# A change to a kernel

A Trainium2 kernel in Tile. Each change is traced through the code before it is run; then its result is given, and at the end why.

## The inputs

From the reference program:

~~~python
D_MODEL = 1024
BATCH = 1
SEQ = 512
DEPTH = 1
CHUNK = 64
POOL_WIDTH = 1024
POOL_WINDOWS = (2, 4, 8, 16)
POOL_GROUPS = len(POOL_WINDOWS)
POOL_GROUP_WIDTH = POOL_WIDTH // POOL_GROUPS
HGRN_WIDTH = 1024
HGRN_EXPAND = 128
HGRN_HEADS = HGRN_WIDTH // HGRN_EXPAND
HGRN_HEAD_V = HGRN_WIDTH // HGRN_HEADS
MIX_WIDTH = POOL_WIDTH + HGRN_WIDTH
IN_WIDTH = 2 * POOL_WIDTH + 4 * HGRN_WIDTH
EPS = 1e-6
GRID_W = 64
CTX_LEN = 256
D_MIX = D_MODEL
C_CONV = D_MIX // 2
CONV_K = 31
N_HEADS = 8
QK_NOPE = 64
QK_ROPE = 32
V_DIM = 64
Q_LORA = 384
KV_LORA = 256
D_FF = 2816
FFN_K = 3
Q_BLOCK = 128
ROPE_THETA = 10000.0
LN_EPS = 1e-5
ALPHA = (2 * DEPTH) ** 0.25
BETA = (8 * DEPTH) ** -0.25
D_IN = 2 * C_CONV + Q_LORA + KV_LORA + QK_ROPE
SOFTMAX_SCALE = (QK_NOPE + QK_ROPE) ** -0.5
_drawn_inputs = setup_inputs
def setup_inputs(seed=0):
    out = dict(first_inputs(seed))
    for name, value in second_inputs(seed + 1).items():
        if name != "x":
            out[name + "_2"] = value
    return out
def setup_inputs(seed=0):
    import zlib
    import numpy as np
    out = dict(_drawn_inputs(seed))
    spreads = {}
    factors = {'ada_b': 4.357,
     'pool_scale': 5.366,
     'hgrn_norm_w': 4.186,
     'norm_post_w': 3.524,
     'ctx_2': 7.958,
     'b_ada_2': 3.485,
     'conv_dw_b_2': 8.0,
     'conv_ln_g_2': 7.4,
     'conv_ln_b_2': 40.026,
     'q_norm_g_2': 8.0,
     'kv_norm_g_2': 8.0,
     'b_o_2': 5.389,
     'ln1_b_2': 2.683,
     'ffn_dw_b_2': 8.0,
     'b_down_2': 5.698,
     'ln2_b_2': 2.823}
    for name, (base, spread) in spreads.items():
        noise = np.random.default_rng([zlib.crc32(name.encode()), seed]).standard_normal(out[name].shape)
        drawn = base * np.exp(spread * noise) if base else spread * noise
        out[name] = __import__('jax').numpy.asarray(drawn.astype(out[name].dtype))
    for name, factor in factors.items():
        out[name] = (out[name] * factor).astype(out[name].dtype)
    return out
~~~

## The kernel

This version passes the check below. Parts that the changes do not touch are left out, as marked.

~~~python
import concourse.bass as bass
import concourse.tile as tile
from concourse import mybir
F32 = mybir.dt.float32
F32R = mybir.dt.float32r
U8 = mybir.dt.uint8
AF = mybir.ActivationFunctionType
ALU = mybir.AluOpType
AX = mybir.AxisListType
PSUM = bass.MemoryType.PSUM
S = 512
D = 1024
P = 128
KD = D // P
NT = S // P
HEADS = 8
CTX = 256
NCT = CTX // P
NKT = NCT + NT
QL = 384
KVL = 256
DFF = 2816
NFF = DFF // P
CONVK = 31
PADC = 16
VPW = 15 + S + 15
POOLW = (2, 4, 8, 16)
PADP = 16
EPS = 1e-6
LN_EPS = 1e-5
ALPHA = float(2.0 ** 0.25)
SM_SCALE = float(96.0 ** -0.5)
LEVELS = (1, 2, 4, 8, 16, 32, 64)
COLS = {}
def _cols(name, n, _at=[0]):
    COLS[name] = (_at[0], n)
    _at[0] += n
    return _at[0]
for _n, _k in (("c", 8), ("c2", 8), ("cc", 8), ("npw", 8), ("ab", 24), ("lbp", 8), ("hnw", 1),
               ("psc", 8), ("b2", 48), ("cw", 4 * CONVK), ("cb", 4), ("clg", 4), ("clb", 4),
               ("qg", 3), ("kg", 2), ("l1g", 8), ("l1b", 8), ("fw", 3 * 2 * NFF), ("fb", 2 * NFF)):
    NCOL = _cols(_n, _k)
ROWS = ("ab_gate", "npost", "b2_g1", "b2_g2", "b_o", "l1g", "l1b", "b_down", "l2g", "l2b")
class Kern:
    def __init__(self, tc, a):
        self.tc, self.nc, self.a = tc, tc.nc, a
        self.items, self.emitted, self.subs, self.taken = [], 0, [], 0
        self.LA = 2
        self.bg, self.turn, self.width = [], 0, 1
        self.spent, self.period = 0.0, 1.3
        self.slots, self.unfinished, self.age = {}, [], 99
    def stage(self, ap):
        n = ap.shape[-1]
        p = self.stages[self.emitted % len(self.stages)]
        st = p.tile([P, 2048], F32, tag="st", bufs=2, name=f"st{self.emitted}")
        self.nc.sync.dma_start(st[:, :n], ap)
        return st
    def add_w(self, ap, sub, where="ring"):
        self.items.append(("w", ap, sub, where))
    def add_fn(self, *fns):
        self.items += [("fn", fn) for fn in fns]
    def emit_next(self):
# ... lines 63 to 68 left out
        _, ap, sub, where = it
# ... lines 70 to 72 left out
        pool, tag, bufs = self.slots[where]
        for j in range(ap.shape[-1] // sub):
            hi = pool.tile([P, 1024], F32R, tag=tag, bufs=bufs, name=f"wh{i}_{j}")
            lo = pool.tile([P, 1024], F32R, tag=tag, bufs=bufs, name=f"wl{i}_{j}")
            self.split(hi[:, :sub], lo[:, :sub], st[:, j * sub:(j + 1) * sub])
            self.subs.append((hi, lo))
    def ahead(self, n):
        while len(self.subs) < self.taken + n and self.emitted < len(self.items):
            self.emit_next()
    def fns(self):
        while self.emitted < len(self.items) and self.items[self.emitted][0] == "fn":
            self.emit_next()
        self.finish()
    def w(self, la=None):
        self.ahead(1 + (self.LA if la is None else la))
        r = self.subs[self.taken]
        self.subs[self.taken] = None
        self.taken += 1
        return r
    def tick(self):
        if self.bg:
            g = self.bg[self.turn % min(self.width, len(self.bg))]
            self.turn += 1
            if next(g, self) is self:
                self.bg.remove(g)
    def drain(self, n=0):
        while len(self.bg) > n:
            self.tick()
    def pass_time(self, t):
        self.spent += t
        while self.spent >= self.period:
            self.spent -= self.period
            self.tick()
    def mm3(self, out, L, R, first, last):
        mm = self.nc.tensor.matmul
        mm(out, L[0], R[0], start=first, stop=False)
        mm(out, L[0], R[1], start=False, stop=False)
        mm(out, L[1], R[0], start=False, stop=last)
        self.pass_time(out.shape[-1] * (0.65 / 512))
    def ps(self, name):
        return self.p_ps.tile([P, 512], F32, tag="ps", name=name)
    def pz(self, name):
        return self.p_ps.tile([P, 512], F32, tag="z", name=name)
    def small(self, tag, name, n=1):
        return self.p_small.tile([P, n], F32, tag=tag, name=name)
    def col(self, name, i=0, n=1):
        o = COLS[name][0] + i
        return self.cols[:, o:o + n]
    def row(self, t, name, tag=None, bufs=1):
        if tag is not None:
            t = t.tile([P, D], F32, tag=tag, bufs=bufs, name=f"row_{name}")
        i = ROWS.index(name)
        self.nc.sync.dma_start(t, self.a["rows"][i:i + 1, :].to_broadcast([P, D]))
        return t
    def split(self, hi, lo, src):
        self.nc.scalar.activation(hi, src, AF.Copy)
        self.nc.vector.tensor_tensor(lo, src, hi.bitcast(F32), ALU.subtract)
    def rstd(self, out, ssq, scale, eps, n=1):
        self.nc.vector.tensor_scalar(out, ssq, scale, eps, ALU.mult, ALU.add)
        self.nc.gpsimd.tensor_tensor(out, out, self.mhalf[:, :n], ALU.pow)
    def bn(self, name):
        return self.small("bn", f"bn_{name}", 12)
    def ln_scale(self, name, st, n):
        mv = self.small("mv", f"mv_{name}", 2)
        self.nc.vector.bn_aggr(mv, st[:, :6 * n])
        rs = self.small("rs", f"rs_{name}")
        self.rstd(rs, mv[:, 1:2], 1.0, LN_EPS)
        return mv[:, 0:1], rs
    def ln_apply(self, name, dst, src, mean, rs):
        nm = self.small("nm", f"nm_{name}")
        self.nc.vector.tensor_scalar(nm, mean, rs, -1.0, ALU.mult, ALU.mult)
        self.nc.scalar.activation(dst, src, AF.Identity, bias=nm, scale=rs)
    def ln_apply2(self, name, t, mean, rs):
        self.nc.vector.tensor_scalar(t[:, :512], t[:, :512], mean, rs, ALU.subtract, ALU.mult)
        self.ln_apply(name, t[:, 512:], t[:, 512:], mean, rs)
    def stats(self, st, i, src):
        self.nc.vector.bn_stats(st[:, 6 * i:6 * i + 6], src)
    def ada_sum(self, name, ap, cvec):
        nc = self.nc
        st = self.stage(ap).rearrange("p (k n) -> p k n", k=KD)
        acc = [self.p_small.tile([P, 256], F32, tag="acc", bufs=3, name=f"acc_{name}_{ci}") for ci in range(len(cvec))]
        for ci, cv in enumerate(cvec):
            nc.vector.tensor_scalar(acc[ci], st[:, 0, :], self.cs[:, cv:cv + 1], None, ALU.mult)
        for k in range(1, KD):
            for ci, cv in enumerate(cvec):
                nc.vector.scalar_tensor_tensor(acc[ci], st[:, k, :], self.cs[:, cv + k:cv + k + 1], acc[ci], ALU.mult, ALU.add)
        return acc
    def finish(self, keep=0, age=0):
        u = self.unfinished
        while u and (sum(x[0] for x in u) > keep or u[0][1] <= self.emitted - age):
            u.pop(0)[2]()
    def ada_cols(self, name, ap, cvec, use):
        n = len(cvec)
        def fn():
            self.finish(3 - n, 99)
            acc = self.ada_sum(name, ap, cvec)
            def end():
                pt = self.ps(f"pc_{name}")
                for ci in range(n):
                    for j in range(2):
                        self.nc.tensor.matmul(pt[:, j * n + ci:j * n + ci + 1], acc[ci][:, j * P:(j + 1) * P], self.ones[:, 0:1], start=True, stop=True)
                for ci in range(n):
                    use(ci, pt[:, ci:ci + 1], pt[:, n + ci:n + ci + 1])
            self.unfinished.append((n, self.emitted, end))
        return fn
    def ada_pair(self, name, ap, use):
        nc = self.nc
        state = {}
        def half(h):
            st = self.stage(ap[h]).rearrange("p (k n) -> p k n", k=4)
            if h == 0:
                state["acc"] = self.p_f.tile([P, 512], F32, tag="accp", bufs=2, name=f"acc_{name}")
            acc = state["acc"]
            for kk in range(4):
                k = 4 * h + kk
                if k == 0:
                    nc.vector.tensor_scalar(acc, st[:, kk, :], self.cs[:, k:k + 1], None, ALU.mult)
                else:
                    nc.vector.scalar_tensor_tensor(acc, st[:, kk, :], self.cs[:, k:k + 1], acc, ALU.mult, ALU.add)
        def end():
            pt = self.ps(f"pc_{name}")
            for j in range(4):
                nc.tensor.matmul(pt[:, j:j + 1], state["acc"][:, j * P:(j + 1) * P], self.ones[:, 0:1], start=True, stop=True)
            use(pt)
        return [lambda: half(0), lambda: half(1)], end
    def ada_row(self, name, ap, cv, use):
        def fn():
            self.finish(2, 99)
            acc, = self.ada_sum(name, ap, (cv,))
            def end():
                pt = self.ps(f"pb_{name}")
                self.nc.tensor.matmul(pt[:, :256], self.ones, acc, start=True, stop=True)
                use(pt[:, :256])
            self.unfinished.append((1, self.emitted, end))
        return fn
    def build(self):
        tc, nc, a = self.tc, self.nc, self.a
        from contextlib import ExitStack
        def pool(name, stack, space=None, bufs=1):
            kw = {} if space is None else {"space": space}
            return stack.enter_context(tc.tile_pool(name=name, bufs=bufs, reuse_waits="tile", **kw))
        with ExitStack() as es:
# ... lines 215 to 221 left out
            with ExitStack() as s1:
                self.p_ps = pool("psA", s1, PSUM, 4)
                with ExitStack() as s2:
                    self.p_mix = pool("mix", s2)
                    self.slots["mix"] = (self.p_mix, "mx", 14)
                    self.mix = [None] * 16
                    with ExitStack() as s3:
                        self.p_f = pool("p0", s3)
                        self.stages = [self.p_stage, self.p_f]
                        z6 = self.start()
                    self.stages = [self.p_stage]
                    with ExitStack() as s3:
                        self.p_f = pool("p1", s3)
                        self.mixer(z6)
                    self.p_f = pool("p1o", s2)
                    self.slots["hx"] = (self.p_f, "hx", 4)
                    cn = self.phase_wout()
                s3 = es.enter_context(ExitStack())
                self.p_2 = pool("p2", s3)
                with ExitStack() as s4:
                    self.p_f = pool("p2i", s4)
                    self.phase2_in(cn)
            with ExitStack() as s1:
                self.p_ps = pool("psB", s1, PSUM, 2)
                self.p_ps2 = pool("psB2", s1, PSUM, 3)
                with ExitStack() as s4:
                    self.p_f = pool("p2a", s4)
                    self.attention()
            s3.close()
            self.p_ps = pool("psC", es, PSUM, 4)
            with ExitStack() as s4:
                self.p_f = pool("p3", s4)
                self.slots["wx"] = (self.p_f, "wx", 8)
                up = self.phase_wo()
            self.p_f = pool("p4", es)
            self.phase_ffn(up)
    def constants(self):
        nc, a, pc = self.nc, self.a, self.p_const
        self.cols = pc.tile([P, NCOL], F32, name="cols")
        nc.sync.dma_start(self.cols, a["cols"])
        self.ident = pc.tile([P, P], F32, name="ident")
        nc.sync.dma_start(self.ident, a["ident"])
        self.ones = pc.tile([P, P], F32, name="ones")
        nc.vector.memset(self.ones, 1.0)
        self.mhalf = pc.tile([P, 4], F32, name="mhalf")
        nc.vector.memset(self.mhalf, -0.5)
        self.mask = pc.tile([P, len(LEVELS), 256], U8, name="mask")
        self.rc = pc.tile([P, 4, 16], F32, name="rc")
        self.cosn = pc.tile([P, NT, 16], F32, name="cosn")
        self.sinn = pc.tile([P, NT, 16], F32, name="sinn")
        self.krs = pc.tile([P, NKT, 32], F32, name="krs")
        self.H = self.p_H.tile([P, KD, 2, S], F32R, name="H")
        self.g1 = self.p_H.tile([P, D], F32, name="g1")
        self.g2 = self.p_H.tile([P, D], F32, name="g2")
        self.scr = [[nc.dram_tensor(f"scr{i}_{m}", [P, D], F32, kind="Internal").ap() for m in range(NT)] for i in range(2)]
    def late_constants(self):
        nc, a = self.nc, self.a
        st = self.p_stage.tile([P, 2048], F32, tag="st", bufs=2, name="maskf")
        nc.sync.dma_start(st[:, :448], a["mask"])
        nc.gpsimd.tensor_copy(self.mask.rearrange("p l (c t) -> p l c t", c=NT),
                              st[:, :448].rearrange("p (l t) -> p l t", t=64)[:, :, None, :].to_broadcast([P, len(LEVELS), NT, 64]))
        nc.sync.dma_start(self.rc, a["rc"])
        nc.sync.dma_start(self.cosn, a["cosn"])
        nc.sync.dma_start(self.sinn, a["sinn"])
    def schedule(self):
        nc, a, pc = self.nc, self.a, self.p_const
        A = self.A = pc.tile([P, 8], F32, name="A")
        B = self.B = pc.tile([P, 8], F32, name="B")
        self.A1 = pc.tile([P, 2, 16], F32, name="A1")
        self.A3 = pc.tile([P, 16], F32, name="A3")
        b1 = pc.tile([P, 8], F32, name="b1")
        b21 = pc.tile([P, 16], F32, name="b21")
# ... lines 294 to 297 left out
        def use_ada1(j):
            def use(pt):
                for i in range(2):
                    k = 2 * j + i
                    nc.scalar.activation(A[:, k:k + 1], pt[:, 2 * i:2 * i + 1], AF.Identity, bias=b1[:, k:k + 1], scale=self.col("npw", k))
                    nc.scalar.activation(B[:, k:k + 1], pt[:, 2 * i + 1:2 * i + 2], AF.Identity, bias=self.col("ab", k))
            return use
        def use_sc1(k):
            def use(ci, sc, sh):
                ts(self.A1[:, ci, k:k + 1], sc, b21[:, k:k + 1], None, ALU.add)
                ts(self.A1[:, ci, 8 + k:9 + k], sh, self.col("b2", k), None, ALU.add)
            return use
        def use_sc2(k):
            def use(ci, sc, sh):
                t = self.small("t2", f"t2_{k}", 2)
                ts(t[:, 0:1], sc, b21[:, 8 + k:9 + k], None, ALU.add)
                ts(t[:, 1:2], sh, self.col("b2", 24 + k), None, ALU.add)
                nc.vector.tensor_tensor(self.A3[:, k:k + 1], t[:, 0:1], self.col("l1g", k), ALU.mult)
                nc.vector.scalar_tensor_tensor(self.A3[:, 8 + k:9 + k], t[:, 0:1], self.col("l1b", k), t[:, 1:2], ALU.mult, ALU.add)
            return use
        def use_gate(j):
            def use(pt):
                g = self.gw[:, j * 256:(j + 1) * 256]
                nc.vector.tensor_tensor(g, pt, g, ALU.add)
                nc.vector.tensor_tensor(g, g, self.row_np[:, j * 256:(j + 1) * 256], ALU.mult)
            return use
        def use_g(which, j):
            def use(pt):
                g = (self.g1 if which == 1 else self.g2)[:, j * 256:(j + 1) * 256]
                nc.vector.tensor_tensor(g, pt, g, ALU.add)
            return use
# ... lines 329 to 342 left out
        for j in range(3, 24):
            self.add_w(wi[j - 3], 1024)
            if fill:
                self.add_fn(fill.pop(0))
            if j >= 17 and j % 2 == 1:
                self.add_w(a["pool_w"][(j - 17) // 2], 512)
                self.add_fn(adg1[(j - 17) // 2])
        for j in range(8):
            self.add_w(a["w_out"][j], 1024, "ring" if j < 7 else "mix")
            if 1 <= j < 5:
                self.add_fn(adg[j - 1])
        self.add_w(a["w_kv2"][:, :1728], 864, "mix")
        self.add_w(a["w_kv2"][:, 1728:], 576)
        self.add_w(a["w_u2"][0], 1024)
        self.add_w(a["w_u2"][1], 1024)
        self.add_w(a["w_ukv"], 1024)
        for j in range(2):
            self.add_w(a["w_cq2"][j], 768)
        self.add_w(a["w_u2"][2], 1024)
        self.add_w(a["w_uq"][:, 0:1536], 768)
        self.add_w(a["w_uq"][:, 1536:2304], 768)
        self.add_w(a["w_u2"][3], 1024)
        self.adg2 = adg2
    def schedule2(self):
        a = self.a
        for j in range(4):
            self.add_w(a["w_o"][j], 1024, "ring" if j < 3 else "wx")
        for j in range(22):
            self.add_w(a["w_up"][j], 1024, "wx" if j < 1 else "ring")
            if 4 <= j < 8:
                self.add_fn(self.adg2[j - 4])
        for n in range(2):
            for j in range(6):
                u = a["w_down"][n * 6 + j]
                self.add_w(u if j < 5 else u[:, :1024], 1024)
    def start(self):
        nc, a, pc, pf, H = self.nc, self.a, self.p_const, self.p_f, self.H
        self.cs = pc.tile([P, 24], F32, name="cs")
        nc.scalar.activation(self.cs, self.col("c", 0, 24), AF.Sigmoid)
        nc.vector.tensor_tensor(self.cs, self.cs, self.col("c", 0, 24), ALU.mult)
        lb = self.lb = pc.tile([P, 8], F32, name="lb")
        oml = self.oml = pc.tile([P, 8], F32, name="oml")
        lt = pc.tile([P, 3, 8], F32, name="lt")
# ... lines 386 to 394 left out
        for m in range(NT):
            if m == 3:
                self.emit_next()
            t = pf.tile([P, D], F32, tag="x", bufs=4, name=f"x{m}")
# ... lines 399 to 402 left out
        ssq = pc.tile([P, 8], F32, name="ssq")
        for m in range(NT):
            for j in range(2):
                sq = pf.tile([P, S], F32, tag="sq", name=f"sq{m}_{j}")
# ... lines 407 to 417 left out
        def take_x(n):
            for k in range(len(xT), n):
                t = pf.tile([P, S], F32, tag="xT", bufs=8, name=f"xTs{k}")
                nc.scalar.activation(t, pts[k], AF.Copy)
                xT.append(t)
        for j in range(-1, 4):
            if j < 3:
                take_x(2)
                self.ad1_end[j + 1]()
                for k in (2 * j + 2, 2 * j + 3):
                    hf = pf.tile([P, S], F32, tag="hf", bufs=2, name=f"hf{k}")
# ... lines 429 to 443 left out
    def fi(self, name, n=S):
        return self.p_f.tile([P, PADP + S], F32, tag="fi", bufs=8, name=name)[:, :n]
    def fh(self, name, n=S):
        return self.p_f.tile([P, PADP + S], F32, tag="fh", bufs=8, name=name)[:, :n]
    def kq(self, name):
        return self.p_f.tile([P, S], F32, tag="kq", bufs=4, name=name)
    def ztile(self, name, psum=None):
        w, H = self.w(), self.H
        z = (psum or self.pz)(f"z_{name}")
        for k in range(KD):
            self.mm3(z, [t[:, k * P:(k + 1) * P] for t in w], (H[:, k, 0, :], H[:, k, 1, :]), k == 0, k == KD - 1)
        return z
    def zhalves(self, names):
        H = self.H
        ws = [self.w(0) for _ in names]
        zs = [self.pz(f"z_{n}") for n in names]
        def half(i, m):
            ms = slice(m * 256, (m + 1) * 256)
            for k in range(KD):
                self.mm3(zs[i][:, ms], [t[:, k * P:(k + 1) * P] for t in ws[i]], (H[:, k, 0, ms], H[:, k, 1, ms]), k == 0, k == KD - 1)
        return zs, half
    def take_f(self, h, z):
        f = self.fi(f"f{h}")
        self.nc.scalar.activation(f, z, AF.Sigmoid)
        self.nc.scalar.activation(f, f, AF.Identity, bias=self.lb[:, h:h + 1], scale=self.oml[:, h:h + 1])
        return f
    def take_q(self, h, z):
        q = self.fi(f"q{h}")
        self.nc.scalar.activation(q, z, AF.Copy)
        return q
    def take_g(self, name, z):
        g = self.fi(f"g{name}")
        self.nc.scalar.activation(g, z, AF.Sigmoid)
        self.nc.vector.tensor_tensor(g, z, g, ALU.mult)
        return g
    def put_mix(self, i, src):
        if i in (6, 7):
            hi, lo = self.H[:, i, 0, :], self.H[:, i, 1, :]
        else:
            t = self.p_mix.tile([P, 1024], F32R, tag="mx", bufs=14, name=f"mix{i}")
            hi, lo = t[:, :512], t[:, 512:]
        self.split(hi, lo, src)
        self.mix[i] = (hi, lo)
# ... lines 487 to 490 left out
        nc.scalar.activation(kr, f, AF.Copy, bias=1.0, scale=-1.0)
# ... lines 492 to 502 left out
        tv, to = f, 0
# ... lines 504 to 559 left out
    def mixer(self, z6):
        nc, pf, H = self.nc, self.p_f, self.H
        V = self.Vm = [pf.tile([P, D], F32, tag="V", bufs=NT, name=f"V{m}") for m in range(NT)]
        def vhalf(n):
            pts = [self.pz(f"v{n}_{m}") for m in range(NT)]
            for s in range(4):
                w = self.w()
                for m in range(NT):
                    for kk in range(2):
                        k = 2 * s + kk
                        self.mm3(pts[m], (H[:, k, 0, m * P:(m + 1) * P], H[:, k, 1, m * P:(m + 1) * P]),
                                 [t[:, kk * 512:(kk + 1) * 512] for t in w], k == 0, k == KD - 1)
            for m in range(NT):
                nc.scalar.activation(V[m][:, n * 512:(n + 1) * 512], pts[m], AF.Copy)
        def fqg(h):
            f = self.take_f(h, self.ztile(f"f{h}"))
            q = self.take_q(h, self.ztile(f"q{h}"))
            return self.head(h, f, q, self.take_g(f"h{h}", self.ztile(f"g{h}")))
# ... lines 578 to 590 left out
    def pool_branch(self):
        nc, pf = self.nc, self.p_f
        self.row(self.g1, "b2_g1")
        L = PADP + S
        for g in range(4):
# ... lines 596 to 606 left out
            for k in range(2):
# ... lines 608 to 617 left out
                dr = pf.tile([P, 2, S], F32R, tag="dr", name=f"dr{g}_{k}")
# ... lines 619 to 625 left out
    def to_H(self, name, ms, src, A, B, dst=None):
# ... lines 627 to 630 left out
        for b in range(KD // nk):
            pt = self.ps(f"tH_{name}{ms[0]}_{b}")
            hf = self.p_f.tile([P, S], F32, tag="hf", bufs=2, name=f"hf_{name}{ms[0]}_{b}")
# ... lines 634 to 649 left out
        def part(pt, w, s, m):
            for kk in range(2):
                k = 2 * s + kk
                self.mm3(pt, lhs(k, m), [t[:, kk * 512:(kk + 1) * 512] for t in w], k == 0, k == nk - 1)
# ... lines 654 to 671 left out
    def phase_wout(self):
        nc, a, pf, H = self.nc, self.a, self.p_f, self.H
        tt, stt = nc.vector.tensor_tensor, nc.vector.scalar_tensor_tensor
        gw = self.gw = pf.tile([P, D], F32, tag="gw", name="gw")
        self.row(gw, "ab_gate")
        self.row_np = self.row(pf, "npost", "rown")
        hc = [pf.tile([P, 2, 2, CTX], F32R, tag="hx", bufs=4, name=f"hc{k}") for k in range(4)]
        for i in range(NCT):
            t = pf.tile([P, D], F32, tag="cx", bufs=2, name=f"cx{i}")
# ... lines 681 to 686 left out
        ssy = self.p_const.tile([P, 2, NT], F32, name="ssy")
        def half0(left):
            out = []
            for m in range(NT):
                y = pf.tile([P, S], F32, tag="yl", bufs=4, name=f"yl{m}")
                nc.scalar.activation(y, left[m], AF.Square, accum_out=ssy[:, 0, m:m + 1])
                tt(y, left[m], gw[:, :512], ALU.mult)
                out.append(y)
            return out
        korder = list(range(8, 16)) + list(range(8))
        def lhs(k, m):
            return [t[:, m * P:(m + 1) * P] for t in self.mix[korder[k]]]
        ys = []
        def beside(m, i):
            if (m, i) == (3, 2):
                T([0, 1])
        def T(m):
            self.to_H("n", m, [ys[i] for i in m], self.A1[:, 0, 0:8], self.A1[:, 0, 8:16])
        for m, yl, yr in self.proj_N("wo1", lhs, 16, half0, 4, 3, beside):
            xt = pf.tile([P, D], F32, tag="cx", bufs=2, name=f"xr{m}")
            nc.sync.dma_start(xt, a["x"][m * P:(m + 1) * P, :])
            y = pf.tile([P, D], F32, tag="y", bufs=3, name=f"y{m}")
# ... lines 709 to 728 left out
        cn = [self.kv_norm("c", i, pc[i], i) for i in range(NCT)]
        def latent(m):
            pt = self.pz(f"ckl{m}")
            for k in range(KD):
                self.mm3(pt[:, :288], (H[:, k, 0, m * P:(m + 1) * P], H[:, k, 1, m * P:(m + 1) * P]),
                         [t[:, k % 3 * 288:k % 3 * 288 + 288] for t in wk[k // 3]], k == 0, k == KD - 1)
            cn.append(self.kv_norm("l", m, pt, NCT + m))
# ... lines 736 to 742 left out
    def kv_norm(self, name, i, pt, at):
        nc = self.nc
        ss = self.small("rs", f"ssk{name}{i}")
        t = self.p_f.tile([P, KVL], F32, tag="ck", bufs=4, name=f"cn{name}{i}")
        nc.scalar.activation(t, pt[:, :256], AF.Square, accum_out=ss)
        self.rstd(ss, ss, 1.0 / KVL, LN_EPS)
        nc.scalar.activation(t, pt[:, :256], AF.Copy, scale=ss)
        nc.vector.tensor_copy(self.krs[:, at, :], pt[:, 256:288])
        return t
    def kv_T(self, name, cn, out):
        for k in range(2):
            pT = self.ps(f"ckT{name}{k}")
            for i, t in enumerate(cn):
                self.nc.tensor.transpose(pT[:, i * P:(i + 1) * P], t[:, k * P:(k + 1) * P], self.ident)
            self.nc.scalar.activation(out[k], pT[:, :len(cn) * P], AF.Copy, scale=self.col("kg", k))
    def kv_proj(self, lhs):
        nc, pf = self.nc, self.p_f
        wk, wv = self.w(0), self.w()
        pend = None
        for i in range(NKT):
# ... lines 763 to 765 left out
            kn = pf.tile([P, HEADS, 96], F32, tag="kn", bufs=2, name=f"kn{i}")
# ... lines 767 to 775 left out
        return pend
    def heads_T(self, name, src, dst, c):
        nc = self.nc
        for g in range(2):
            pt = self.ps(f"hT_{name}_{g}")
            for h in range(4):
                nc.tensor.transpose(pt[:96, h * P:(h + 1) * P], src[:, 4 * g + h, :], self.ident)
            o = dst[:96, 4 * g:4 * g + 4, c * P:(c + 1) * P]
            nc.scalar.activation(o, pt[:96, :].rearrange("p (h t) -> p h t", h=4), AF.Copy)
    def rope(self, name, v, cos, sin, shape):
        ts = [self.p_f.tile([P] + shape, F32, tag="rp", bufs=4, name=f"rp{name}{i}") for i in range(4)]
        x1, x2 = v[:, :, 0:16], v[:, :, 16:32]
        tt = self.nc.gpsimd.tensor_tensor
        tt(ts[0], x1, cos, ALU.mult)
        tt(ts[1], x2, sin, ALU.mult)
        tt(ts[2], x2, cos, ALU.mult)
        tt(ts[3], x1, sin, ALU.mult)
        tt(x1, ts[0], ts[1], ALU.subtract)
        tt(x2, ts[2], ts[3], ALU.add)
    def gate(self, j, za, zg):
        nc, pf, p2 = self.nc, self.p_f, self.p_2
        vp = p2.tile([P, VPW], F32, tag="vp", bufs=4, name=f"vp{j}")
        nc.vector.memset(vp[:, 0:15], 0.0)
        nc.vector.memset(vp[:, 15 + S:], 0.0)
        sg = pf.tile([P, S], F32, tag="hf", bufs=2, name=f"usg{j}")
        nc.scalar.activation(sg, zg, AF.Sigmoid)
        nc.vector.tensor_tensor(vp[:, 15:15 + S], za, sg, ALU.mult)
        ca = p2.tile([P, S], F32, tag="ca", bufs=4, name=f"ca{j}")
        self.vp.append(vp)
        self.ca.append(ca)
        self.bg.append(self.conv(j, vp, ca))
    def conv(self, j, vp, ca):
        nc = self.nc
        o = j * CONVK
        nc.scalar.activation(ca, vp[:, 0:S], AF.Identity, bias=self.col("cb", j), scale=self.col("cw", o))
        for t in range(1, CONVK):
            nc.vector.scalar_tensor_tensor(ca, vp[:, t:t + S], self.col("cw", o + t), ca, ALU.mult, ALU.add)
            yield
    def conv_norm(self):
        nc, H = self.nc, self.H
        yn = []
        for m in range(NT):
            pt = self.ps(f"cvt{m}")
            for j in range(4):
                nc.tensor.transpose(pt[:, j * P:(j + 1) * P], self.ca[j][:, m * P:(m + 1) * P], self.ident)
            yield
            st = self.bn(f"cv{m}")
            self.stats(st, 0, pt)
            t = self.vp[m][:, :S]
            self.ln_apply(f"cv{m}", t, pt, *self.ln_scale(f"cv{m}", st, 1))
            yn.append(t)
            yield
        for j in range(4):
            pt = self.ps(f"cvb{j}")
            for m in range(NT):
                nc.tensor.transpose(pt[:, m * P:(m + 1) * P], yn[m][:, j * P:(j + 1) * P], self.ident)
            yield
            nc.scalar.activation(self.ca[j], pt, AF.Silu, bias=self.col("clb", j), scale=self.col("clg", j))
            self.split(H[:, j, 0, :], H[:, j, 1, :], self.ca[j])
            yield
    def phase2_in(self, cn):
        nc, a, pf, H, p2 = self.nc, self.a, self.p_f, self.H, self.p_2
        self.width, self.period, self.spent = 1, 0.85, 0.0
        self.KT = p2.tile([P, HEADS, NKT * P], F32, tag="KT", name="KT")
        self.V = [p2.tile([P, 512], F32, tag="V", bufs=NKT, name=f"Vk{i}") for i in range(NKT)]
        self.QT = p2.tile([P, HEADS, S], F32, tag="QT", name="QT")
        self.ca, self.vp = [], []
        za = self.ztile("ua0")
        self.gate(0, za, self.ztile("ug0"))
        za = self.ztile("ua1")
        ckc = pf.tile([P, 2, 512], F32R, tag="ckc", name="ckc")
        self.split(ckc[:, 0, :], ckc[:, 1, :], self.g2[:, :512])
        ckl = [pf.tile([P, 2, S], F32R, tag="ckl", bufs=2, name=f"cklT{k}") for k in range(2)]
        tf = [pf.tile([P, S], F32, tag="hf", bufs=2, name=f"ckf{k}") for k in range(2)]
        self.kv_T("l", cn, tf)
        for k in range(2):
            self.split(ckl[k][:, 0, :], ckl[k][:, 1, :], tf[k])
        self.rope("k", self.krs[:, NCT:, :], self.cosn, self.sinn, [NT, 16])
        self.gate(1, za, self.ztile("ug1"))
        def lhs(k, i):
            if i < NCT:
                return [ckc[:, s, k * CTX + i * P:k * CTX + (i + 1) * P] for s in range(2)]
            return [ckl[k][:, s, (i - NCT) * P:(i - NCT + 1) * P] for s in range(2)]
        pend = self.kv_proj(lhs)
        pts = [self.pz(f"cq{m}") for m in range(NT)]
        for s in range(4):
            w = self.w()
            for m in range(NT):
                for kk in range(2):
                    k = 2 * s + kk
                    self.mm3(pts[m][:, :QL], (H[:, k, 0, m * P:(m + 1) * P], H[:, k, 1, m * P:(m + 1) * P]),
                             [t[:, kk * QL:(kk + 1) * QL] for t in w], k == 0, k == KD - 1)
            if s == 0:
                self.heads_T(*pend)
        cq = []
        for m in range(NT):
            ss = self.small("rs", f"ssq{m}")
            t = pf.tile([P, QL], F32, tag="cn", bufs=4, name=f"cqn{m}")
            nc.scalar.activation(t, pts[m][:, :QL], AF.Square, accum_out=ss)
            self.rstd(ss, ss, 1.0 / QL, LN_EPS)
            nc.scalar.activation(t, pts[m][:, :QL], AF.Copy, scale=ss)
            cq.append(t)
        za = self.ztile("ua2")
        cqT = []
        for k in range(3):
            pT = self.ps(f"cqT{k}")
            for m in range(NT):
                nc.tensor.transpose(pT[:, m * P:(m + 1) * P], cq[m][:, k * P:(k + 1) * P], self.ident)
            tf = pf.tile([P, S], F32, tag="hf", bufs=2, name=f"cqf{k}")
            nc.scalar.activation(tf, pT, AF.Copy, scale=self.col("qg", k))
            t = pf.tile([P, 2, S], F32R, tag="cqT", bufs=3, name=f"cqTs{k}")
            self.split(t[:, 0, :], t[:, 1, :], tf)
            cqT.append(t)
        self.gate(2, za, self.ztile("ug2"))
        wq = [self.w(0) for _ in range(3)]
        pend = None
        for m in range(NT):
            qn = pf.tile([P, HEADS, 96], F32, tag="kn", bufs=2, name=f"qn{m}")
            for g in range(2):
                pq = self.pz(f"pq{m}_{g}")
                for k in range(3):
                    self.mm3(pq[:, :384], (cqT[k][:, 0, m * P:(m + 1) * P], cqT[k][:, 1, m * P:(m + 1) * P]),
                             [t[:, g * 384:(g + 1) * 384] for t in wq[k]], k == 0, k == 2)
                nc.scalar.activation(qn[:, 4 * g:4 * g + 4, :], pq[:, :384].rearrange("p (h d) -> p h d", h=4), AF.Copy)
            self.rope(f"q{m}", qn[:, :, 64:96], self.cosn[:, m:m + 1, :].to_broadcast([P, HEADS, 16]),
                      self.sinn[:, m:m + 1, :].to_broadcast([P, HEADS, 16]), [HEADS, 16])
            if pend is not None:
                self.heads_T(*pend)
            pend = (f"q{m}", qn, self.QT, m)
        self.heads_T(*pend)
    def attention(self):
        nc, a, pf, H = self.nc, self.a, self.p_f, self.H
        self.row(self.g2, "b2_g2")
        self.schedule2()
        def scores(h, i):
            s = self.p_ps2.tile([P, 1024], F32, tag="ps2", name=f"s{h}_{i}")[:, :768]
            q = self.QT[:96, h, i * P:(i + 1) * P]
            nc.tensor.matmul(s[:, 0:512], q, self.KT[:96, h, 0:512], start=True, stop=True)
            nc.tensor.matmul(s[:, 512:768], q, self.KT[:96, h, 512:768], start=True, stop=True)
            sm = self.small("sm", f"sm{h}_{i}", 4)
            nc.vector.tensor_reduce(sm[:, 0:1], s, AX.X, ALU.max)
            nc.vector.tensor_scalar(sm[:, 1:2], sm[:, 0:1], -SM_SCALE, None, ALU.mult)
            p = pf.tile([P, 768], F32, tag="p", bufs=4, name=f"p{h}_{i}")
            nc.scalar.activation(p, s, AF.Exp, bias=sm[:, 1:2], scale=SM_SCALE, accum_out=sm[:, 2:3])
            nc.vector.reciprocal(sm[:, 3:4], sm[:, 2:3])
            nc.vector.tensor_scalar(p, p, sm[:, 3:4], None, ALU.mult)
            return p
        def probs_T(h, i, p, pT):
            t = self.p_ps2.tile([P, 1024], F32, tag="ps2", name=f"t{h}_{i}")[:, :768]
            for c in range(NKT):
                nc.tensor.transpose(t[:, c * P:(c + 1) * P], p[:, c * P:(c + 1) * P], self.ident)
            nc.scalar.activation(pT[:, :, i * P:(i + 1) * P], t.rearrange("p (c q) -> p c q", c=NKT), AF.Copy)
        ot = {}
        def pv(h, pT):
            o = self.ps(f"o{h}")
            for c in range(NKT):
                nc.tensor.matmul(o[:64, :], self.V[c][:, h * 64:(h + 1) * 64], pT[:, c, :], start=c == 0, stop=c == NKT - 1)
            j = h // 2
            if h % 2 == 0:
                ot[j] = pf.tile([P, S], F32, tag="ot", bufs=2, name=f"ot{j}")
            nc.scalar.activation(ot[j][(h % 2) * 64:(h % 2) * 64 + 64, :], o[:64, :], AF.Copy)
            if h % 2 == 1:
                self.split(H[:, 4 + j, 0, :], H[:, 4 + j, 1, :], ot[j])
        todo = [(h, i) for h in range(HEADS) for i in range(NT)]
        ps, pT = {}, {}
        LAG = 2
        for n in range(len(todo) + LAG):
            if n < len(todo):
                ps[n] = scores(*todo[n])
                self.pass_time(1.3)
                if n == 1:
                    za = self.ztile("ua3", self.ps)
                    self.gate(3, za, self.ztile("ug3", self.ps))
                    self.bg.append(self.conv_norm())
            m = n - LAG
            if m >= 0:
                h, i = todo[m]
                if i == 0:
                    pT[h] = pf.tile([P, NKT, S], F32, tag="pT", bufs=2, name=f"pT{h}")
                probs_T(h, i, ps.pop(m), pT[h])
                self.pass_time(0.65)
                if i == 0 and h > 0:
                    pv(h - 1, pT[h - 1])
                    self.pass_time(5.2)
        self.drain()
        pv(HEADS - 1, pT[HEADS - 1])
    def phase_wo(self):
        nc, a, pf, H = self.nc, self.a, self.p_f, self.H
        tt, stt = nc.vector.tensor_tensor, nc.vector.scalar_tensor_tensor
        gb = self.row(pf, "b_o", "r1")
        tt(gb, gb, self.g1, ALU.mult)
        r1 = []
        for m in range(NT):
            t = pf.tile([P, D], F32, tag="n", bufs=4, name=f"rn{m}")
            nc.sync.dma_start(t, self.scr[0][m])
            stt(t, t, ALPHA, gb, ALU.mult, ALU.add)
            r1.append(t)
        z, st = {}, {}
        def half(m, j, src):
            js = slice(512 * j, 512 * j + 512)
            tt(z[m][:, js], src, self.g1[:, js], ALU.mult)
            tt(z[m][:, js], z[m][:, js], r1[m][:, js], ALU.add)
            self.stats(st[m], j, z[m][:, js])
        def half0(left):
            for m in range(NT):
                z[m] = pf.tile([P, D], F32, tag="z", bufs=4, name=f"z{m}")
                st[m] = self.bn(f"m{m}")
                half(m, 0, left[m])
            return left
        def lhs(k, m):
            return H[:, k, 0, m * P:(m + 1) * P], H[:, k, 1, m * P:(m + 1) * P]
        def beside(m, i):
            if (m, i) == (3, 2):
                T([0, 1])
        def T(m):
            self.to_H("m", m, [z[i] for i in m], self.A3[:, 0:8], self.A3[:, 8:16])
        for m, _, zr in self.proj_N("wo2", lhs, 8, half0, 4, 2, beside):
            half(m, 1, zr)
            self.ln_apply2(f"m{m}", z[m], *self.ln_scale(f"m{m}", st[m], 2))
            nc.scalar.dma_start(self.scr[1][m], z[m])
        T([2])
        zs, part = self.zhalves([f"up{j}_{i}" for j in range(2) for i in range(2)])
        part(0, 0)
        part(1, 0)
        T([3])
        part(2, 0)
        part(3, 0)
        for i in range(4):
            part(i, 1)
        return zs
    def phase_ffn(self, first):
        nc, a, pf = self.nc, self.a, self.p_f
        act = []
        tt, stt = nc.vector.tensor_tensor, nc.vector.scalar_tensor_tensor
        for j in range(NFF):
            y = pf.tile([P, 2, S], F32, tag="t", bufs=4, name=f"fy{j}")
# ... lines 1012 to 1019 left out
            at = pf.tile([P, 2, S], F32R, tag="a", bufs=NFF, name=f"a{j}")
# ... lines 1021 to 1031 left out
        for m in range(NT):
            t = pf.tile([P, D], F32, tag="t", bufs=4, name=f"fz{m}")
# ... lines 1034 to 1038 left out
        def half(m, j, src):
            js = slice(512 * j, 512 * j + 512)
            tt(src, src, self.g2[:, js], ALU.mult)
            tt(z[m][:, js], z[m][:, js], src, ALU.add)
            self.stats(st[m], j, z[m][:, js])
        def half0(left):
            for m in range(NT):
                half(m, 0, left[m])
            return left
        def lhs(k, m):
            return act[k][:, 0, m * P:(m + 1) * P], act[k][:, 1, m * P:(m + 1) * P]
        for m, _, zr in self.proj_N("dn", lhs, NFF, half0, 3, 0, lambda m, i: None):
# ... lines 1051 to 1057 left out
def _tiles(w):
    k, m = w.shape
    return w.reshape(k // P, P, m // P, P).transpose(2, 1, 0, 3)
def _pairs(t):
    n, p, k, c = t.shape
    return t.reshape(n // 2, 2, p, k, c).transpose(0, 2, 1, 3, 4).reshape(n // 2, p, 2 * k * c)
def _rows(w, per=4):
    k, n = w.shape
    return w.reshape(k // P // per, per, P, n).transpose(0, 2, 1, 3).reshape(k // P // per, P, per * n)
def _ada(w, order):
    d, n = w.shape
    t = w.reshape(KD, P, n // P, P)[:, :, order, :].transpose(2, 1, 0, 3)
    n = len(order) // 2
    return t.reshape(n, 2, P, KD, P).transpose(0, 2, 3, 1, 4).reshape(n, P, KD * 256)
def _ada_pairs(w, order):
    d, n = w.shape
    t = w.reshape(KD, P, n // P, P)[:, :, order, :].reshape(2, 4, P, len(order) // 4, 512)
    return t.transpose(3, 0, 2, 1, 4).reshape(len(order) // 2, P, 2048)
def pack(i):
# ... lines 1077 to 1106 left out
    third = [g(h) for h in range(4, 8) for g in (f, q, gh)]
    last = [x for g in range(4) for x in (u(2 * g), u(2 * g + 1), gp(2 * g), gp(2 * g + 1))]
    v = w[:, 4096:5120]
    o["w_in0"] = t[first].transpose(2, 1, 0, 3).reshape(4, 2, P, 6 * P).transpose(0, 2, 1, 3).reshape(4, P, 12 * P)
    o["w_in"] = cat([_rows(v[:, :512]), _pairs(t[second]), _rows(v[:, 512:]), _pairs(t[third]), _pairs(t[last])])
    o["pool_w"] = i["pool_w"][0].reshape(4, 2, P, 256).transpose(0, 2, 1, 3).reshape(4, P, 512)
    wo = cat([i["w_out"][0][1024:], i["w_out"][0][:1024]])
    o["w_out"] = cat([_rows(wo[:, :512]), _rows(wo[:, 512:])])
    w2 = i["w_in_2"][0]
    t2 = _tiles(w2[:, :1024])
    o["w_u2"] = _pairs(t2[[x for j in range(4) for x in (j, 4 + j)]])
    o["w_cq2"] = _rows(w2[:, 1024:1024 + QL])
    o["w_kv2"] = _rows(w2[:, 1024 + QL:], KD)[0]
    uk = i["w_ukv_2"][0].reshape(KVL, HEADS, 2, 64).transpose(0, 2, 1, 3).reshape(2, P, 2, 512)
    o["w_ukv"] = uk.transpose(1, 2, 0, 3).reshape(P, 2048)
    o["w_uq"] = i["w_uq_2"][0].reshape(3, P, 768).transpose(1, 0, 2).reshape(P, 2304)
    w = i["w_o_2"][0]
    o["w_o"] = cat([_rows(w[:, :512]), _rows(w[:, 512:])])
    o["w_up"] = _pairs(_tiles(i["w_up_2"][0])[inter])
    w = i["w_down_2"][0].reshape(NFF, P, 2, 512).transpose(2, 1, 0, 3)
    wd = np.zeros((2, P, 24, 512), w.dtype)
    wd[:, :, :NFF] = w
    o["w_down"] = wd.reshape(2, P, 6, 4, 512).transpose(0, 2, 1, 3, 4).reshape(12, P, 2048)
    o["ident"] = np.eye(P, dtype=np.float32)
    mask = np.zeros((P, len(LEVELS), 64), np.float32)
    for li, cc in enumerate(LEVELS):
        for col in range(64):
            j = col // cc
            mask[2 * cc * j:2 * cc * j + cc, li, col] = 1
    o["mask"] = mask.reshape(P, -1)
    cnt = np.arange(1, 17, dtype=np.float32)
    rc = np.stack([np.float32(1) / np.minimum(cnt, np.float32(wd_)) for wd_ in POOLW])
# ... lines 1139 to 1145 left out
def kernel(**inputs):
    import numpy as np
    import concourse.bacc as bacc
    from concourse.bass_utils import run_bass_kernel_spmd as run
    arrays = pack(inputs)
    nc = bacc.Bacc("TRN2", target_bir_lowering=False, num_devices=1)
    args = {n: nc.dram_tensor(f"in_{n}", v.shape, mybir.dt.from_np(v.dtype), kind="ExternalInput").ap() for n, v in arrays.items()}
    args["out"] = nc.dram_tensor("out", [S, D], F32, kind="ExternalOutput").ap()
    with tile.TileContext(nc) as tc:
        Kern(tc, args).build()
    r = run(nc, [{f"in_{n}": v for n, v in arrays.items()}], core_ids=[0])
    return np.asarray(r.results[0]["out"]).reshape(1, S, D)
~~~

## The check

Each version is built for the chip and then run in the instruction-level simulator with its race detector on. The run must end, and the outputs must be finite and agree with the reference within bounds. A version can fail by a data race, a semaphore race, a deadlock, NaN or inf, wrong values, a read of memory that it has not written, or a refusal by the build. The simulator fills memory that was never written with NaN and refuses most reads of bytes that still belong to an earlier tile. Tile gives a tile its slot at its first write; tiles of one tag take their slots in the order in which the code first writes them, while other ready work may be reordered; a deadlock over slots is found when the kernel is built. The race detector takes semaphore waits and drains, with what follows from them, as order. Queue order serves between TensorE's matmuls and transposes, except in the row-tile case below; on another engine it does not order a compute instruction's write after an earlier compute instruction's read, whatever the distance. It also counts as data races, when nothing orders them, two engines on one PSUM bank and 32-partition quadrant, reads included; two matmuls from different row tiles of one tiling mode into one bank and quadrant; and two Pool instructions in which different Q7 cores both read or both write the same 16 partitions, the cores being counted from each operand's start partition. A wait on an engine's compute instruction covers its earlier compute instructions. Most reads of SBUF or PSUM bytes last written under another tensor's name are refused, padding included.

## Change 1, to the kernel above

~~~diff
--- before.py
+++ after.py
@@ -30,6 +30,7 @@
 LN_EPS = 1e-5
 ALPHA = float(2.0 ** 0.25)
 SM_SCALE = float(96.0 ** -0.5)
+OUT_ORDER = (4, 5, 6, 0, 1, 2, 3, 7)
 LEVELS = (1, 2, 4, 8, 16, 32, 64)
 COLS = {}
 def _cols(name, n, _at=[0]):
@@ -240,13 +241,13 @@
                 self.p_2 = pool("p2", s3)
                 with ExitStack() as s4:
                     self.p_f = pool("p2i", s4)
-                    self.phase2_in(cn)
+                    q3 = self.phase2_in(cn)
             with ExitStack() as s1:
                 self.p_ps = pool("psB", s1, PSUM, 2)
                 self.p_ps2 = pool("psB2", s1, PSUM, 3)
                 with ExitStack() as s4:
                     self.p_f = pool("p2a", s4)
-                    self.attention()
+                    self.attention(*q3)
             s3.close()
             self.p_ps = pool("psC", es, PSUM, 4)
             with ExitStack() as s4:
@@ -358,10 +359,10 @@
         self.add_w(a["w_ukv"], 1024)
         for j in range(2):
             self.add_w(a["w_cq2"][j], 768)
-        self.add_w(a["w_u2"][2], 1024)
+        for j in range(2, 4):
+            self.add_w(a["w_u2"][j], 1024)
         self.add_w(a["w_uq"][:, 0:1536], 768)
         self.add_w(a["w_uq"][:, 1536:2304], 768)
-        self.add_w(a["w_u2"][3], 1024)
         self.adg2 = adg2
     def schedule2(self):
         a = self.a
@@ -811,9 +812,9 @@
         for t in range(1, CONVK):
             nc.vector.scalar_tensor_tensor(ca, vp[:, t:t + S], self.col("cw", o + t), ca, ALU.mult, ALU.add)
             yield
-    def conv_norm(self):
-        nc, H = self.nc, self.H
-        yn = []
+    def conv_rows(self):
+        nc = self.nc
+        self.yn = []
         for m in range(NT):
             pt = self.ps(f"cvt{m}")
             for j in range(4):
@@ -823,16 +824,15 @@
             self.stats(st, 0, pt)
             t = self.vp[m][:, :S]
             self.ln_apply(f"cv{m}", t, pt, *self.ln_scale(f"cv{m}", st, 1))
-            yn.append(t)
+            self.yn.append(t)
             yield
-        for j in range(4):
-            pt = self.ps(f"cvb{j}")
-            for m in range(NT):
-                nc.tensor.transpose(pt[:, m * P:(m + 1) * P], yn[m][:, j * P:(j + 1) * P], self.ident)
-            yield
-            nc.scalar.activation(self.ca[j], pt, AF.Silu, bias=self.col("clb", j), scale=self.col("clg", j))
-            self.split(H[:, j, 0, :], H[:, j, 1, :], self.ca[j])
-            yield
+    def conv_out(self, j):
+        nc, H = self.nc, self.H
+        pt = self.ps(f"cvb{j}")
+        for m in range(NT):
+            nc.tensor.transpose(pt[:, m * P:(m + 1) * P], self.yn[m][:, j * P:(j + 1) * P], self.ident)
+        nc.scalar.activation(self.ca[j], pt, AF.Silu, bias=self.col("clb", j), scale=self.col("clg", j))
+        self.split(H[:, j, 0, :], H[:, j, 1, :], self.ca[j])
     def phase2_in(self, cn):
         nc, a, pf, H, p2 = self.nc, self.a, self.p_f, self.H, self.p_2
         self.width, self.period, self.spent = 1, 0.85, 0.0
@@ -875,35 +875,45 @@
             self.rstd(ss, ss, 1.0 / QL, LN_EPS)
             nc.scalar.activation(t, pts[m][:, :QL], AF.Copy, scale=ss)
             cq.append(t)
-        za = self.ztile("ua2")
+        za = self.ztile("ua2", self.ps)
         cqT = []
+        cq3 = p2.tile([P, 3, 2, P], F32R, name="cq3")
         for k in range(3):
             pT = self.ps(f"cqT{k}")
             for m in range(NT):
                 nc.tensor.transpose(pT[:, m * P:(m + 1) * P], cq[m][:, k * P:(k + 1) * P], self.ident)
             tf = pf.tile([P, S], F32, tag="hf", bufs=2, name=f"cqf{k}")
             nc.scalar.activation(tf, pT, AF.Copy, scale=self.col("qg", k))
-            t = pf.tile([P, 2, S], F32R, tag="cqT", bufs=3, name=f"cqTs{k}")
-            self.split(t[:, 0, :], t[:, 1, :], tf)
+            t = pf.tile([P, 2, 384], F32R, tag="cqT", bufs=3, name=f"cqTs{k}")
+            self.split(t[:, 0, :], t[:, 1, :], tf[:, :384])
+            self.split(cq3[:, k, 0, :], cq3[:, k, 1, :], tf[:, 384:])
             cqT.append(t)
         self.gate(2, za, self.ztile("ug2"))
+        za = self.ztile("ua3")
+        self.gate(3, za, self.ztile("ug3"))
+        self.bg.append(self.conv_rows())
         wq = [self.w(0) for _ in range(3)]
         pend = None
-        for m in range(NT):
-            qn = pf.tile([P, HEADS, 96], F32, tag="kn", bufs=2, name=f"qn{m}")
-            for g in range(2):
-                pq = self.pz(f"pq{m}_{g}")
-                for k in range(3):
-                    self.mm3(pq[:, :384], (cqT[k][:, 0, m * P:(m + 1) * P], cqT[k][:, 1, m * P:(m + 1) * P]),
-                             [t[:, g * 384:(g + 1) * 384] for t in wq[k]], k == 0, k == 2)
-                nc.scalar.activation(qn[:, 4 * g:4 * g + 4, :], pq[:, :384].rearrange("p (h d) -> p h d", h=4), AF.Copy)
-            self.rope(f"q{m}", qn[:, :, 64:96], self.cosn[:, m:m + 1, :].to_broadcast([P, HEADS, 16]),
-                      self.sinn[:, m:m + 1, :].to_broadcast([P, HEADS, 16]), [HEADS, 16])
+        for m in range(NT - 1):
+            ms = slice(m * P, (m + 1) * P)
+            n = self.queries(m, [(t[:, 0, ms], t[:, 1, ms]) for t in cqT], wq, self.pz, pf)
             if pend is not None:
                 self.heads_T(*pend)
-            pend = (f"q{m}", qn, self.QT, m)
+            pend = n
         self.heads_T(*pend)
-    def attention(self):
+        return [(cq3[:, k, 0, :], cq3[:, k, 1, :]) for k in range(3)], wq
+    def queries(self, m, cq, wq, psum, pool):
+        qn = pool.tile([P, HEADS, 96], F32, tag="kn", bufs=2 if m < NT - 1 else 1, name=f"qn{m}")
+        for g in range(2):
+            pq = psum(f"pq{m}_{g}")
+            for k in range(3):
+                self.mm3(pq[:, :384], cq[k],
+                         [t[:, g * 384:(g + 1) * 384] for t in wq[k]], k == 0, k == 2)
+            self.nc.scalar.activation(qn[:, 4 * g:4 * g + 4, :], pq[:, :384].rearrange("p (h d) -> p h d", h=4), AF.Copy)
+        self.rope(f"q{m}", qn[:, :, 64:96], self.cosn[:, m:m + 1, :].to_broadcast([P, HEADS, 16]),
+                  self.sinn[:, m:m + 1, :].to_broadcast([P, HEADS, 16]), [HEADS, 16])
+        return f"q{m}", qn, self.QT, m
+    def attention(self, *q3):
         nc, a, pf, H = self.nc, self.a, self.p_f, self.H
         self.row(self.g2, "b2_g2")
         self.schedule2()
@@ -944,10 +954,15 @@
                 ps[n] = scores(*todo[n])
                 self.pass_time(1.3)
                 if n == 1:
-                    za = self.ztile("ua3", self.ps)
-                    self.gate(3, za, self.ztile("ug3", self.ps))
-                    self.bg.append(self.conv_norm())
+                    last = self.queries(NT - 1, *q3, self.ps, self.p_2)
+                if n == 2:
+                    self.heads_T(*last)
             m = n - LAG
+            if n >= len(todo):
+                if n == len(todo):
+                    self.drain()
+                self.conv_out(2 * (n - len(todo)))
+                self.conv_out(2 * (n - len(todo)) + 1)
             if m >= 0:
                 h, i = todo[m]
                 if i == 0:
@@ -957,7 +972,6 @@
                 if i == 0 and h > 0:
                     pv(h - 1, pT[h - 1])
                     self.pass_time(5.2)
-        self.drain()
         pv(HEADS - 1, pT[HEADS - 1])
     def phase_wo(self):
         nc, a, pf, H = self.nc, self.a, self.p_f, self.H
@@ -983,6 +997,7 @@
                 half(m, 0, left[m])
             return left
         def lhs(k, m):
+            k = OUT_ORDER[k]
             return H[:, k, 0, m * P:(m + 1) * P], H[:, k, 1, m * P:(m + 1) * P]
         def beside(m, i):
             if (m, i) == (3, 2):
@@ -1120,7 +1135,7 @@
     uk = i["w_ukv_2"][0].reshape(KVL, HEADS, 2, 64).transpose(0, 2, 1, 3).reshape(2, P, 2, 512)
     o["w_ukv"] = uk.transpose(1, 2, 0, 3).reshape(P, 2048)
     o["w_uq"] = i["w_uq_2"][0].reshape(3, P, 768).transpose(1, 0, 2).reshape(P, 2304)
-    w = i["w_o_2"][0]
+    w = i["w_o_2"][0].reshape(KD, P, D)[list(OUT_ORDER)].reshape(D, D)
     o["w_o"] = cat([_rows(w[:, :512]), _rows(w[:, 512:])])
     o["w_up"] = _pairs(_tiles(i["w_up_2"][0])[inter])
     w = i["w_down_2"][0].reshape(NFF, P, 2, 512).transpose(2, 1, 0, 3)
~~~

### Trace

1. The diff, hunk by hunk.
 - `OUT_ORDER` is a new tuple of 8 block indices.
 - `build`: `q3` is carried from `phase2_in` to `attention(*q3)`.
 - `schedule`: `w_u2[3]` moves ahead of `w_uq`.
 - `conv_norm` splits into the generator `conv_rows` (tag `ps`, `vp[m]`) and the plain function `conv_out(j)` (tag `ps`, `ca[j]`, `H[:, j]`).
 - `phase2_in`: `ua2` goes to tag `ps`. `cq3` is [P,3,2,128] in `p2`, and `cqT` shrinks to 384 columns. Gate 3 and `conv_rows` move in, and queries run for m=0..2.
 - `queries` is new. Query block 3 is made in `attention` at n=1 with `kn` in `p_2`, and `heads_T` runs at n=2.
 - `conv_out` is called at n=32 and 33, and the final drain moves to n=32.
 - `phase_wo` and `pack`: the k order of `w_o` is permuted.

2. Weight order. After four `w()` calls for `cq`, the code takes ua2, ug2, ua3, ug3, then three `self.w(0)`. The schedule now gives `w_u2[2]` (2 subs), `w_u2[3]` (2), and `w_uq` 1536/768 = 2 plus 1. Every take meets its own weight.

3. Could the ring hold too many live pairs? At ua2 `ahead(3)` brings in ua2, ug2, ua3, ug3: four pairs. The old order had ua2, ug2, uq0, uq1: also four. At ua3 it is ua3, ug3, uq0, uq1, again four. The third `w(0)` adds uq2 with uq0 and uq1 held: three. No `w()` follows in `attention`, so nothing in the ring is written while `wq` waits for n=1. In `phase_wo` the first `w()` advances to T+3, which rounds to w_o0 and w_o1, four subs. That is the same bound the earlier prefetch of w_o0 would reach there. `proj_N` is left out in part, but it draws from the same sequence of subs. Demand on the ring does not rise.

4. PSUM in `phase2_in`. psA has `ps` 4 and `z` 4, one bank each. `ua2` takes one `ps` slot and stays until gate 2. `cqT0..2` take the other three, each drained by its own activation. Tag `z` then holds ug2, followed by ua3 and ug3, after the four `cq` tiles are evacuated. No first write needs a slot whose last reader comes later.

5. Can `conv_rows` write `cvt0` in psA and read it after psA closes, since it yields between the transposes and `stats`? `width` is 1, so `tick` serves `bg[0]` until it ends, and `conv_rows` is fifth in line. Each `conv` needs 31 ticks, 124 in all. After gate 0 the time is ua1 and ug1 10.4, `cq` 32 × 0.4875 = 15.6, ua2 to ug3 20.8, and queries 18 × 0.4875 = 8.8. For `kv_proj`, left out in part, 6 × 2 × 2 matmul groups of 512 would give 15.6. The sum 71.2 / 0.85 is about 84 ticks. Some 40 ticks are missing, so `conv_rows` starts only under psB.

6. Is `conv_rows` over before `conv_out`? At n=32 `self.drain()` precedes `self.conv_out(0)`, so `self.yn` has four entries whatever the count. Attention offers over 100 ticks, and about 49 are needed. n=32 gives j=0,1 and n=33 gives j=2,3. All of `H[:, 0..3]` is written before `phase_wo`, and the only remaining earlier readers of H, ua3 and ug3, come before in the code.

7. `vp[m][:, :S]` is overwritten by `ln_apply`. All four convs finished first in traced order, so the last reader of each `vp` is already recorded. `conv_out` writes `ca[j]` after all the `cvt` transposes that read it. These write-after-read pairs are recorded dependencies on the overlapping bytes of named tiles.

8. psB has `ps` 2. At n=1 `pq3_0` and `pq3_1` are each filled and drained. At n=2 `heads_T` uses two in turn. In mid-attention one `cvt` may be held over a yield while `pv` takes the other slot and releases it by its own copy. At n=32 nothing is held. Two slots suffice.

9. Query block 3. `split(cq3[:, k, 0, :], cq3[:, k, 1, :], tf[:, 384:])` writes every byte, 128 columns for each k. The first three blocks use `ms` up to 384, which fits `cqT`. `attention(*q3)` unpacks into the list of pairs and `wq`, and the call `self.queries(NT - 1, *q3, self.ps, self.p_2)` fills m, cq, wq, psum, pool in order. Operands are 128×128 F32R stationary and 128×384 F32R moving, within one bank.

10. Is QT columns 384:512 read before it is written? scores n=0,1,2 read i=0,1,2. `heads_T(*last)` is traced at n=2 after scores(0,2), and scores(0,3) comes at n=3. The write covers all 8 heads. `qn3` is complete: columns 0..95 come from the copy, and rope then rewrites 64..95. Rope's Pool instructions all start at partition 0, so each core keeps its own 16 partitions, and their dependent pairs are Tile's to wait on.

11. Space. p2 gains 3072 (`cq3`) and 3072 (`kn`). p2i loses 3 × 1024, net +3072. p2a gains `rp` 4 × 512 = 2048 and loses `hf` 4096, net +4096. p2 is about 76 KB and p2i 39,936 bytes, some 116 KB together; with p2a it is near 115 KB. On the same base, the earlier mix 57,344 plus p1o's `gw`, `rown`, `hx`, `cx`, `yl`, `y`, `hf`, `ck` 61,440 come to 118,784. The new stages stay below a peak that already fits.

12. `cn` lies in the closed p1o and is read in `kv_T`. Could the shifted p2i put a tile written earlier over it? The new p2 tags come after `vp` and `ca`, which keep their places. `hf` and `ckc` move up by 6 KB to about 76–84 KB above the base, while `ck` lies near 114 KB by the printed order of tags. Only late tags such as `cqT`, written after `kv_T`, could touch it. The exact layout depends on lines left out; no conflict shows.

13. Output projection. `list(OUT_ORDER)` puts original row block OUT_ORDER[k] at position k, and `lhs` reads `H[:, OUT_ORDER[k]]`. k=0 pairs 4 with 4, k=3 pairs 0 with 0, and k=7 pairs 7 with 7. It is a permutation of 0..7, so the sum is the same up to fp32 rounding. `T([0, 1])` writes columns by m, so the order of k does not affect it.

14. Weighing. The riskiest new access is the `cvt` tile held over a yield near the pool change; the queue of four convs ahead of it closes that. Next is QT for block 3, closed by `heads_T(*last)` at n=2. No fault is found on the printed lines, and the remaining doubt is placement in hidden parts. The forecast is that the version passes.

Verdict before the run: it passes the check (chance of passing: 87 in 100).

### Result

The version passed the check.

## Why change 1 passed

A near version read memory that it had not written, or went out of bounds:

~~~text
RuntimeError: Attempt to read data for sbuf tensor wh78_0_5122 (id: 638) accessed memory that's potentially conflicting with
  - wh73_1_4575 (line 76, 
~~~

From that version to this one:

~~~diff
--- before.py
+++ after.py
@@ -360,8 +360,8 @@
         for j in range(2):
             self.add_w(a["w_cq2"][j], 768)
-        self.add_w(a["w_u2"][2], 1024)
+        for j in range(2, 4):
+            self.add_w(a["w_u2"][j], 1024)
         self.add_w(a["w_uq"][:, 0:1536], 768)
         self.add_w(a["w_uq"][:, 1536:2304], 768)
-        self.add_w(a["w_u2"][3], 1024)
         self.adg2 = adg2
     def schedule2(self):
~~~

The easiest place to break was the order in which weights are taken. `w()` returns `self.subs[self.taken]` purely by position and carries no name. Change 1 makes `phase2_in` take ua2, ug2, ua3, ug3 and only then the three `wq` subs. The loop `for j in range(2, 4): self.add_w(a["w_u2"][j], 1024)` ahead of both `w_uq` lines queues them in that order.

The near version kept `w_u2[3]` last. `ztile("ua3")` then received the first sub of `w_uq[:, 0:1536]`. `emit_next` splits only `hi[:, :sub]` with sub 768 into a 1024-wide tile, while `ztile` reads `t[:, k * P:(k + 1) * P]` up to column 1024. Columns 768 to 1023 of that slot still held an earlier tile.

The message fits. If `wh78_0` is that sub, counting back through the queue makes `wh73_1` the second sub of `w_u2[1]`, which is 1024 wide. The item numbers rest partly on left-out lines, so this pairing is likely. The deciding rule is the checker's refusal to read bytes that belong to an earlier tile, together with the code's positional queue. On a chip the near version would multiply by the wrong weights (not run).

The trace in hindsight. The forecast was right. Step 2 decided it by matching the takes to the queue.

Step 11 is false in two places. "with p2a it is near 115 KB": p2 is 76,256 bytes unpadded and p2a 43,008 (`p` 12,288, `ot` 4,096, `pT` 24,576, `rp` 2,048), together 119,264. "stay below a peak that already fits": that exceeds the cited 118,784. The earlier mix plus p1's printed tags `V`, `fi`, `fh`, `kq`, `dr` reach 119,808, which does cover it on the same base.

Step 5's tick count recounts correctly but assumes `kv_proj`; steps 3, 11 and 12 also lean on left-out lines. The pass settles space, `cn` placement and the PSUM slots.

To carry over. When a change moves consumers of a positional weight queue, replay the takes against the `add_w` order with each sub's width, since a narrower sub leaves stale columns in a fixed-width tile.
